# A change to a kernel

A Trainium2 kernel in Tile. Each change is traced through the code before it is run; then its result is given, and at the end why.

## The inputs

From the reference program:

~~~python
D_MODEL = 2048
BATCH = 1
SEQ = 256
DEPTH = 2
LRU_WIDTH = D_MODEL // 2
LRU_HEADS = 4
LRU_BLOCK = LRU_WIDTH // LRU_HEADS
CONV_WIDTH = 4
LRU_C = 8.0
HGRN_WIDTH = D_MODEL // 2
HGRN_EXPAND = 128
HGRN_HEADS = HGRN_WIDTH // HGRN_EXPAND
HGRN_HEAD_V = HGRN_WIDTH // HGRN_HEADS
HGRN_CHUNK = 64
ATTN_HEADS = 16
HEAD_DIM = D_MODEL // ATTN_HEADS
ROPE_DIM = HEAD_DIM // 4
ROPE_THETA = 500000.0
DILATED_GROUPS = ((128, 1), (512, 4), (2048, 16))
DSWA_BLOCK = 128
D_FF = 4 * D_MODEL
NORM_EPS = 1e-6
N_EVEN = (DEPTH + 1) // 2
N_ODD = DEPTH // 2
IN_SPLITS = (LRU_WIDTH, 2 * LRU_WIDTH, 2 * LRU_WIDTH + HGRN_WIDTH,
             2 * LRU_WIDTH + 2 * HGRN_WIDTH, 2 * LRU_WIDTH + 3 * HGRN_WIDTH)
IN_COLS = 2 * LRU_WIDTH + 4 * HGRN_WIDTH
kernel_name = 'hybrid_rglru_hgrn2_dilated_swa'
F32 = jnp.float32
~~~

## The kernel

This version passes the check below. Parts that the changes do not touch are left out, as marked.

~~~python
import math
from contextlib import ExitStack
import numpy as np
import concourse.bass as bass
import concourse.tile as tile
from concourse import mybir
from concourse._compat import with_exitstack
F32 = mybir.dt.float32
F32R = mybir.dt.float32r
BF16 = mybir.dt.bfloat16
I32 = mybir.dt.int32
I8 = mybir.dt.int8
AF = mybir.ActivationFunctionType
OP = mybir.AluOpType
AX = mybir.AxisListType
PSUM = bass.MemoryType.PSUM
P = 128
S = 256
D = 2048
KB = D // P
EPS = 1e-6
LEVELS = (1, 2, 4, 8, 16, 32, 64)
NLEV = len(LEVELS)
COLS = {}
# ... lines 25 to 30 left out
NCOL = _at
TC_ID, TC_LNC, TC_FREQ = 0, 128, 512
NTAB = 528
@with_exitstack
def trunk_kernel(ctx, tc, head, x, xtok, xback, cols, tab, masks, pos, fin, w_in, w_gate, w_out, w_qkv, w_o, w1, w2, out):
    nc = tc.nc
    pool = lambda name, bufs=1, **kw: ctx.enter_context(tc.tile_pool(name=name, bufs=bufs, **kw))
    nc.alloc_sbuf_tensor("arena", [P, RING * 2048], F32, side="right")
    base = nc.sbuf_top
    place = lambda name, dtype, n: nc.alloc_sbuf_tensor_at(f"{name}{n}", [P, 2048], dtype, offset=base + n * 8192)[:, :]
    ring = [(place("raw", F32, n), place("low", F32R, n)) for n in range(RING)]
    cst = pool("cst")
    act = pool("act")
    whi = pool("whi", 3)
    tmp = pool("tmp", 2)
    mixers = ExitStack()
    pmm = pool("pmm", 3, space=PSUM)
    psc = pool("psc", 1, space=PSUM)
    stream = lambda: tc.high_priority(offset=PRIO)
    urgent = lambda: tc.high_priority(offset=URGENT)
    class InOrder:
        on = False
        def __init__(self, engine):
            self.engine, self.last = engine, []
        def __getattr__(self, name):
            call = getattr(self.engine, name)
            def issue(*args, **kw):
                i = call(*args, **kw)
                if InOrder.on:
                    self.last = [after(i, self.last)]
                return i
            setattr(self, name, issue)
            return issue
    V, A, T = InOrder(nc.vector), InOrder(nc.scalar), nc.tensor
    xall = act.tile([P, KB * S], F32, name="xall")
    xres = xall.rearrange("p (j d) -> p j d", j=2)
    bufa = act.tile([P, KB, 2 * S], F32R, name="bufa")
    class Chunks:
        def __init__(self):
            self.tiles = [act.tile([P, 4, 2 * S], F32R, name=f"bufb{n}") for n in range(4)]
        def __getitem__(self, at):
            k = at[1]
            if isinstance(k, slice):
                n = k.start // 4
                k = slice(k.start - 4 * n, k.stop - 4 * n)
            else:
                n, k = divmod(k, 4)
            return self.tiles[n][(at[0], k) + tuple(at[2:])]
    bufb = Chunks()
    openers = ExitStack()
    opening = openers.enter_context(tc.tile_pool(name="opening", bufs=1))
    head_in = opening.tile([P, 8 * (S + 512) + P], F32, name="both_in")
# ... lines 83 to 85 left out
    x_in = opening.tile([P, 8, S], F32, name="x_in")
    units = []
    made = {}
    loads, casts = [], []
    def plan(src, n):
        units.extend((src, i) for i in range(n))
    wider = lambda src, i: src is w1 and i % 16 == 8 and i != 8
    order_of = lambda src, i: ORDERS[3 if wider(src, i) else 0 if src is w1 and i not in (0, 64) or src is w_o and not i
                                     else 2 if src is w2 and i == 120 else 1]
    def plan2(src, i):
        for what, u in order_of(src, i):
            units.append((src, None if u is None else i + u, what, i))
    for g, step in enumerate(ORDER.split()):
        if step[0] == "G":
            units.append((w_gate, int(step[1])))
        else:
            units.extend((w_in, 4 * PLACE[step] + i) for i in range(4))
    units.extend((w_out, 4 * n + g) for n in range(2) for g in (2, 3, 0, 1))
    plan2(w_out, 8)
# ... lines 105 to 114 left out
    at = [0, 0, 4]
    users = [-1] * RING
    def slot(user):
        assert users[0] < at[1]
        users[:] = users[1:] + [user]
        ring.append(ring.pop(0))
        return ring[-1]
    seeds = []
    class Weights:
        def __init__(self, raw, step=2048, lo=None):
            self.raw = raw and raw[0]
            self.hi = whi.tile([P, 2048], F32R, name="hi")
            self.lo = (lo or raw)[1]
            for at in range(0, 2048, step) if step else ():
                self.split(at, step)
        def split(self, at, n, w=None):
            h, l = self.part(at, n)
            if w is None:
                w = self.raw[:, at:at + n]
            elif len(w.shape) > 2:
                h, l = (t.rearrange("p (k c) -> p k c", c=512) for t in (h, l))
            casts[:] = [after(A.copy(h, w), seeds + casts)]
            def low():
                i = V.tensor_tensor(l, w, h.bitcast(F32), OP.subtract)
                self.ins = getattr(i, "ins", i)
            if InOrder.on and ticks:
                lows.append(low)
            else:
                low()
        def part(self, at, n):
            return self.hi[:, at:at + n], self.lo[:, at:at + n]
    def fetch():
        u = at[0]
        if u >= len(units):
            return
        at[0] += 1
        src, i = units[u][:2]
        while at[2] <= u:
            reserve()
        with stream():
            held.update(have.pop(u))
            if len(units[u]) > 2:
                combine(u, *units[u])
                return
            made[u] = Weights(held["w"], 2048 if src is w_in else 1024)
    held, have, queue = {}, {}, []
    def needed(u):
        what, then = ((units[v][2:3] or (None,))[0] if v < len(units) else None for v in (u, u + 1))
        return {"t1": 2, "e2": 2, "e3": 0}.get(what, 1) + (then == "t2")
    def reserve():
        u = at[2]
        if u >= len(units):
            return
        at[2] += 1
        got = have[u] = {}
        src, i, what, i0 = (units[u] + (None, None))[:4]
        def load(name, j, home=None, user=u):
            got[name] = slot(user) if home is None else (home.tile([P, 2048], F32, name="bufb2" if home is act else name),)
            queue[:] = [after(nc.sync.dma_start(got[name][0], src[j]), queue)]
            return queue
        with stream():
            if what is None:
                loads[:] = load("w", i)
            elif what == "t1":
                load("t1", i, both)
                load("a", i0, None, next(v for v in range(u, len(units)) if units[v][2] == "a"))
            elif what == "e2":
                load(what, i, None, next(v for v in range(u, len(units)) if units[v][2] == "e3"))
            elif what in ("n", "d"):
                load(what, i)
            elif what == "e1":
                load("e1", i, act)
            if what is not None and what[0] in "te" and what != "e3":
                got["lo"] = slot(u)
            if u + 1 < len(units) and units[u + 1][2:3] == ("t2",):
                load("c", i0 + 5, None, u + 2)
    turned_h = []
    first_sum = []
    def combine(u, src, i, what, i0):
        def add(to, x, y):
            return V.tensor_tensor(held[to][0], held[x][0], held[y][0], OP.add)
        if what == "t1":
            held["s"] = (both.tile([P, 2048], F32, name="s"),)
            i = add("s", "a", "t1")
            first_sum[:] = [after(i, [])]
            if src is w_qkv and i0 == 8:
                after(i, [made[u - 1].ins.name])
        def make(step=2048):
            if what[0] == "e":
                make_more(u, src, what, i0)
                return
            made[u] = Weights(held[{"t1": "s", "t2": "s", "t3": "t1", "t4": "s"}.get(what, what)], step,
                              held["lo"] if what[0] == "t" else None)
        if what == "n" and src is w2 and i0 % 16 == 0 and i == i0 + 6:
            make()
            for name in turned_h:
                tc.add_manual_dep(made[u].ins, name, NOSYNC, reason="order on one engine")
            return
        ahead = units[u + 1][2:3] if u + 1 < len(units) else ()
        if ahead == ("t2",):
            nc.gpsimd.dma_start(held["t1"][0], src[i0 + 5], accum_op=OP.add)
            if (src is w2 and (i0 == LATE_SUM or i0 % 16 == 0)) or (src is w1 and i0 == 64):
                make()
                after(add("s", "s", "c"), [made[u].ins.name])
                return
            add("s", "s", "c")
        make()
        if what == "c":
            nc.gpsimd.dma_start(held["s"][0], src[i0 + 1], accum_op=OP.add)
    def make_more(u, src, what, i0):
        made[u] = Weights(None, 0, held["e2" if what == "e3" else "lo"])
        more, = held["e1"]
        sums_, other = more[:, :1024], more[:, 1024:]
        if what == "e1":
            made[u].split(0, 1024, sums_)
            V.tensor_tensor(sums_, sums_, other, OP.add)
            made[u].split(1024, 1024, sums_)
            nc.gpsimd.dma_start(other, src[i0 + 6][:, :1024], accum_op=OP.add)
        elif what == "e2":
            raw = held["e2"][0]
            V.tensor_tensor(sums_, sums_, raw[:, :1024], OP.add)
            made[u].split(1024, 1024, raw[:, :1024])
            made[u].split(0, 1024, sums_)
            nc.gpsimd.dma_start(sums_, src[i0 + 6][:, 1024:], accum_op=OP.add)
        elif what == "e3":
            made[u].split(0, 1024, other)
            made[u].split(1024, 1024, held["e2"][0][:, 1024:])
        else:
            made[u].split(0, 1024, sums_)
    def fetch_first():
        for u in range(4):
            at[0] += 1
            if u < 2:
                made[u] = Weights(None, 0, slot(u))
                m = u + 1
                for k in range(4 * u, 4 * u + 4, m):
                    piece = slice(at_head(k), at_head(k + m) if k else S + 512 + KB)
                    nc.sync.dma_start(head_in[:, piece], head[:, piece])
                    for i in range(k, k + m):
                        args = (bufa[:, i], block_in(i)[:, :S], gains0[:, i:i + 1])
                        if i:
                            split_to(*args)
                        else:
                            V.tensor_scalar(bufa[:, 0, :S], block_in(0)[:, :S], gains0[:, :1], None, op0=OP.mult)
                        made[u].split((i - 4 * u) * 512, 512, block_in(i)[:, None, S:])
                        if not i:
                            low_to(*args)
                continue
            src, i = units[u]
            made[u] = Weights(slot(u), 0)
            r = made[u].raw
            nc.sync.dma_start(x_in[:, 4 * u - 8:4 * u - 4], x[:, 4 * u - 8:4 * u - 4])
            n = 1024 if u == 2 else 2048
            for m in range(0, 2048, n):
                nc.sync.dma_start(r[:, m:m + n], src[i][:, m:m + n])
            step = 1 if u == 2 else 2
            for m in range(0, 4, step):
                for k in range(4 * u + m, 4 * u + m + step):
                    args = (bufa[:, k], x_in[:, k - 8], gains0[:, k:k + 1])
                    after(high_to(*args), casts if u == 3 else ())
                    low_to(*args)
                made[u].split(512 * m, 512 * step)
    ticks, lanes, lows = [], {}, []
    def settle():
        with stream():
            while lows:
                lows.pop(0)()
    def unit(src, i):
        settle()
        u = at[1]
        assert units[u][0] is src and units[u][1] in (None, i), (u, i)
        at[1] += 1
        if u + 2 >= at[0]:
            fetch()
        while (src is not w_in and at[2] < len(units) and at[2] <= u + (3 if units[at[2]][0] is w_out else 5)
               and users[needed(at[2]) - 1] < u):
            reserve()
        return made.pop(u)
    chain = []
    def mm(*args, **kw):
        chain[:] = [after(T.matmul(*args, **kw), chain)]
    def turn(out_, in_):
        chain[:] = [after(T.transpose(out_, in_, ident), chain)]
    later, turns, steps = [], [], []
    def flush(due=None):
        todo = later[:due]
        del later[:due]
        for f in todo:
            f()
    def turn_some(age=2):
        for t in turns:
            t[0] += 1
        for _ in range(2):
            if turns and turns[0][0] >= age:
                turns.pop(0)[1]()
    def after(ins, names):
        ins = getattr(ins, "ins", ins)
        for n in names:
            tc.add_manual_dep(ins, n, NOSYNC, reason="order on one engine")
        return ins.name
    tables = {AF.Exp: 0, AF.Tanh: 0, AF.Sigmoid: 1, AF.Sqrt: 2, AF.Sin: 3, AF.Abs_reciprocal_sqrt: 4}
    luts = {"kind": None, "now": [], "before": []}
    spare = cst.tile([P, 1], F32, name="spare")
    def lut(out_, in_, func, **kw):
        i = A.activation(out_, in_, func, **kw)
        if luts["kind"] != tables[func]:
            luts.update(kind=tables[func], before=luts["now"], now=[])
        luts["now"].append(after(i, luts["now"][:1] or luts["before"]))
        return i
    def direct(p, w, jobs):
        for blk, mov, first, last in jobs:
            h, l = w.part(blk * P, P)
            mm(p, h, mov[:, :S], start=first, stop=False)
            mm(p, h, mov[:, S:], start=False, stop=False)
            mm(p, l, mov[:, :S], start=False, stop=last)
    def split_to(dst, src, gain=None):
        if gain is None:
            h, l = dst[..., :S], dst[..., S:]
            A.copy(h, src)
            V.tensor_tensor(l, src, h.bitcast(F32), OP.subtract)
        else:
            high_to(dst, src, gain)
            low_to(dst, src, gain)
    def high_to(dst, src, gain):
        return A.activation(dst[:, :S], src, AF.Copy, scale=gain)
    def low_to(dst, src, gain):
        V.scalar_tensor_tensor(dst[:, S:], src, gain, dst[:, :S].bitcast(F32), op0=OP.mult, op1=OP.subtract)
    c_ = cst.tile([P, NCOL + 34], F32, name="c_")[:, :NCOL]
    col = lambda n, i=0, w=1: c_[:, COLS[n][0] + i:COLS[n][0] + i + w]
    ones = tmp.tile([P, ONES], F32, name="nr", bufs=1)[:, :P]
    V.memset(ones, 1.0)
    lut(spare, ones[:, :1], AF.Exp)
    warm = psc.tile([P, P], F32, name="po", bufs=1)
    for _ in range(WARM):
        T.matmul(warm, ones, ones, start=True, stop=True)
    with tc.high_priority():
        fetch_first()
        nc.sync.dma_start(c_, cols)
    opened = [made[3].ins.name]
    tab_ = cst.tile([P, NTAB], F32, name="tab_")
    msk = cst.tile([P, NLEV + 2, P], I8, name="msk")
    ident = tab_[:, TC_ID:TC_ID + P]
    lnc = tab_[:, TC_LNC:TC_LNC + 384]
    epsc = cst.tile([P, 1], F32, name="epsc")
    V.memset(epsc, EPS)
    class Norm:
        def __init__(self, next=True):
            self.next = next
            self.ss = tmp.tile([P, 2, 4], F32, name="ss", bufs=2)
        def add(self, j, n, at=0, m=512, to=None):
            q = tmp.tile([P, S], F32, name="z").bitcast(BF16)
            A.activation(q[:, :m], xres[:, j, n * 512 + at:n * 512 + at + m], AF.Square,
                         accum_out=self.ss[:, j, n:n + 1] if to is None else to)
        def mean(self):
            m = tmp.tile([P, 2], F32, name="nm2", bufs=2)
            V.tensor_reduce(m, self.ss, AX.X, OP.add)
            V.tensor_scalar(m, m, 1.0 / D, EPS, op0=OP.mult, op1=OP.add)
            return m
        def inv_mean(self):
            m = self.mean()
            V.reciprocal(m, m)
            return m
    def rstd(nrm):
        r = tmp.tile([P, 2], F32, name="nr2", bufs=2)
        rsqrt(r, nrm.mean(), 2)
        return r
    def rsqrt(r, v, n):
        t = tmp.tile([P, n], F32, name=f"rs{n}", bufs=2)
        V.tensor_scalar(t.bitcast(I32), v.bitcast(I32), 1, None, op0=OP.logical_shift_right)
        V.tensor_scalar(r.bitcast(I32), t.bitcast(I32), -1.0, float(0x5F3759DF), op0=OP.mult, op1=OP.add)
        for _ in range(3):
            V.tensor_tensor(t, r, r, OP.mult)
            V.scalar_tensor_tensor(t, t, -0.5, v, op0=OP.mult, op1=OP.mult)
            V.scalar_tensor_tensor(r, t, 1.5, r, op0=OP.add, op1=OP.mult)
    def tokens(src, i0, mov, kgs=(0, 1, 2, 3), by_k=False, behind=(), then=()):
        ps = [pmm.tile([P, 512], F32, name="p") for _ in range(2)]
        for g in kgs:
            w = unit(src, i0 + g)
            opens, ends = g == kgs[0], g == kgs[-1]
            hi, lo = ([t[:, i * 512:i * 512 + 512] for i in range(4)] for t in (w.hi, w.lo))
            xs = lambda i, j, at=0: mov[:, 4 * g + i, at + j * P:at + j * P + P]
            if by_k:
                for i in range(4):
                    if ends and i == 1:
                        chain.extend(behind)
                    if src is w_in and not ends:
                        parts = [(j, *p) for p in ((0, hi[i]), (S, hi[i]), (0, lo[i])) for j in range(2)]
                    else:
                        parts = [(j, *p) for j in range(2) for p in ((0, hi[i]), (0, lo[i]), (S, hi[i]))]
                        if opens and not i:
                            parts.insert(1, parts.pop(3))
                    for n, (j, at_, w_) in enumerate(parts):
                        mm(ps[j], xs(i, j, at_), w_, start=opens and not i and at_ == 0 and w_ is hi[0],
                           stop=ends and i == 3 and not any(p[0] == j for p in parts[n + 1:]))
                    if i % 2 and ticks:
                        tick(ticks.pop(0))
            else:
                for j in range(2):
                    if ends and not j:
                        chain.extend(behind)
                    parts = [(i, *p) for i in range(4) for p in ((0, hi[i]), (S, hi[i]))]
                    parts += [(i, 0, lo[i]) for i in range(4)]
                    for n, (i, at_, w_) in enumerate(parts):
                        mm(ps[j], xs(i, j, at_), w_, start=opens and not n, stop=ends and n == 11)
                    if ticks:
                        tick(ticks.pop(0))
# ... lines 421 to 426 left out
    def tick(which):
        for name in which.strip("."):
            if name not in "ab":
                settle()
            with urgent():
                while lanes[name] and next(lanes[name][0], True):
                    lanes[name].pop(0)
        settle()
    def tokens_group(step, rt=None, by_k=False, behind=()):
        ticks[:] = TICKS.get(step, "").split()
        ps = tokens(w_in, 4 * PLACE[step], bufa, by_k=by_k)
        v = vgs.tile([P, 2, 512], F32, name="tk", bufs=7)
        with urgent():
            for j in range(2):
                after(A.activation(v[:, j], ps[j], AF.Copy, scale=1.0 if rt is None else rt[:, j:j + 1]), behind)
        return v
    openers.close()
    vgs = mixers.enter_context(tc.tile_pool(name="vgs", bufs=1))
    wk = mixers.enter_context(tc.tile_pool(name="wk", bufs=2))
    fetch()
    halfs = [after(nc.sync.dma_start(xres[:, 0], xtok[:, 0]), loads)]
    m = tmp.tile([P, 2], F32, name="nm2", bufs=2)
    squares = act.tile([P, 8, S], F32, name="bufb3")
    def square(j):
        q = squares[:, 4 * j:4 * j + 4].rearrange("p m s -> p (m s)").bitcast(BF16)
        return after(A.activation(q, xres[:, j], AF.Square, accum_out=m[:, j:j + 1]), casts[-1:] if j else [])
# ... lines 453 to 459 left out
    rt = tmp.tile([P, 2], F32, name="nr2", bufs=2)
# ... lines 461 to 463 left out
    sp = cst.tile([P, 8], F32, name="sp")
    lam = col("lam", 0, 8)
    e1 = cst.tile([P, 8], F32, name="e1")
    e2 = cst.tile([P, 8], F32, name="e2")
    e3 = cst.tile([P, 8], F32, name="e3")
    after(V.scalar_tensor_tensor(e1, lam, -1.0, lam, op0=OP.mult, op1=OP.min), opened)
    lut(e1, e1, AF.Exp)
    V.tensor_scalar(e2, e1, 2.0, None, op0=OP.add)
# ... lines 472 to 480 left out
    V.scalar_tensor_tensor(sp, e3, 2.0, sp, op0=OP.mult, op1=OP.add)
    sp8 = cst.tile([P, 8], F32, name="sp8")
    V.tensor_scalar(sp8, sp, -8.0, None, op0=OP.mult)
    sp4 = cst.tile([P, 8], F32, name="sp4")
    V.tensor_scalar(sp4, sp, -4.0, None, op0=OP.mult)
    lb = cst.tile([P, 8], F32, name="lb")
    omlb = cst.tile([P, 8], F32, name="omlb")
    ex = cst.tile([P, 24], F32, name="ex")
# ... lines 489 to 500 left out
    def rotary():
        room = wk.tile([P, 128], F32, name="room", bufs=1)
# ... lines 503 to 505 left out
        cosT, sinT = (cst.tile([P, 2, 32], F32, name=name) for name in ("cosT", "sinT"))
# ... lines 507 to 510 left out
        MAGIC = 12582912.0
        V.tensor_scalar(cos, ang, 1.0 / (2.0 * math.pi), None, op0=OP.mult)
        V.tensor_scalar(cos, cos, MAGIC, None, op0=OP.add)
        V.tensor_scalar(cos, cos, MAGIC, None, op0=OP.subtract)
# ... lines 515 to 519 left out
        PI = float(np.nextafter(np.float32(math.pi), np.float32(0)))
# ... lines 521 to 533 left out
    def turned(name, tiles, at, back=False):
        p = psc.tile([P, 2, S], F32, name=name, bufs=2 if name == "pl" else 1)
        for i, (z, m) in enumerate(zip(tiles, at)):
            for j in range(2):
                to = p[:, i, j * P:j * P + P]
                turn(to[:, ::-1] if back and j else to, z[:, j, m * P:m * P + P])
        return p
    def hgrn(c2):
        g, at = c2 // 2, 2 * (c2 % 2)
        bank = "pt" if at else "pd"
        heads = (2 * c2, 2 * c2 + 1)
        slot = 2048 * (c2 % 2)
# ... lines 546 to 563 left out
        kc = wk.tile([P, 2, P], F32, name="kc", bufs=2)
        def gather(c):
            pairs_ = lambda t: t.rearrange("p h (n two c) -> p h n two c", two=2, c=c)
            for j in range(2):
                A.copy(pairs_(kc)[:, :, :, j], pairs_(keys[j])[:, :, :, j])
        yield
        st = wk.tile([P, 2, 3, P], F32, name="st", bufs=2)
        own = st[:, :, :2]
        V.tensor_tensor(own, queries, view(qk, 2 * S, (S, 2), (P - 2 * S, 2), (1, P)), OP.mult)
        high, low = (bufb.tiles[2][:, at + part].rearrange("p (h j s) -> p h j s", h=2, j=2) for part in range(2))
# ... lines 574 to 578 left out
        near = wk.tile([P, 2, 2, P], F32R, name="near", bufs=2)
# ... lines 580 to 584 left out
        while True:
            yield
            if c == 1:
                pd = psc.tile([P, 2, 2, P], F32, name=bank, bufs=1)
            pl = psc.tile([P, 2, P], F32, name="pl", bufs=2)
# ... lines 590 to 621 left out
        po = psc.tile([P, 2, 2, P], F32, name=bank, bufs=1)
# ... lines 623 to 627 left out
        if not at:
            roots[g] = wk.tile([P, 8], F32, name="hs", bufs=2)
        o = wk.tile([P, 2, 2, P], F32, name="ho", bufs=4)
# ... lines 631 to 637 left out
    def finish(g, half):
        if not half:
            hs = roots[g]
            V.tensor_scalar(hs, hs, 1.0 / P, EPS, op0=OP.mult, op1=OP.add)
            roots[g] = wk.tile([P, 8], F32, name="hr", bufs=2)
# ... lines 643 to 645 left out
        for at in pair_:
            o, z = outs[4 * g + at], done[f"g{g}"][:, :, at * P:at * P + P]
            s = tmp.tile([P, S], F32, name="z").rearrange("p (j c) -> p j c", j=2)
# ... lines 649 to 655 left out
        if g and not half:
            bufb.tiles[3] = act.tile([P, 4, 2 * S], F32R, name="bufb3")
        for step in (high_to, low_to):
# ... lines 659 to 661 left out
    xc = wk.tile([P, 8, S], F32, name="xc", bufs=1)
    ones_r = wk.tile([P, P], F32R, name="ones_r", bufs=1)
    A.activation(ones_r, ident, AF.Identity, scale=0.0, bias=1.0)
    def lru_in(n, half):
        b0 = 4 * n + 2 * half
        p = turned("po", [done[f"x{n}"]] * 2, (2 * half, 2 * half + 1), back=True)
        for i in range(2):
            b = b0 + i
            A.activation(xc[:, b], p[:, i], AF.Identity, bias=col("conv_b", b), scale=col("conv_w", 24 + b))
            for t in range(3):
                V.scalar_tensor_tensor(xc[:, b, 3 - t:], p[:, i, :S - 3 + t], col("conv_w", 8 * t + b),
                                       xc[:, b, 3 - t:], op0=OP.mult, op1=OP.add)
            yield
        split_to(bufb[:, b0:b0 + 2], xc[:, b0:b0 + 2])
        yield
    def lru_gates(gp):
        w = unit(w_gate, gp)
        room = rooms[gp] = act.tile([P, 8, S], F32, name="bufb3")
        for m in range(4):
            b = 4 * gp + m
            p = psc.tile([P, 512], F32, name="pl", bufs=2) if m % 2 else pmm.tile([P, 512], F32, name="p")
            for gate in range(2):
                direct(p[:, gate * S:gate * S + S], w,
                       [(gate * 8 + 2 * m + k, bufb[:, (b // 2) * 2 + k], k == 0, k == 1) for k in range(2)])
            with urgent():
                for gate, bname in enumerate(("b_a", "b_i")):
                    lut(room[:, 4 * gate + m], p[:, gate * S:gate * S + S], AF.Sigmoid, bias=col(bname, b))
# ... lines 689 to 709 left out
    def lru_gelu(n):
        y = done[f"y{n}"]
        q = outs[f"y{n}"] = vgs.tile([P, 2, 512], F32, name="tk", bufs=7)
        for j in range(2):
            A.activation(q[:, j], y[:, j], AF.Square, scale=math.sqrt(0.044715))
            V.scalar_tensor_tensor(q[:, j], q[:, j], 1.0, y[:, j], op0=OP.add, op1=OP.mult)
            lut(q[:, j], q[:, j], AF.Sigmoid, scale=2.0 * math.sqrt(2.0 / math.pi))
            V.tensor_tensor(y[:, j], y[:, j], q[:, j], OP.mult)
            yield
    def lru_out(n, half):
        b0 = 4 * n + 2 * half
        p = turned("pt" if half else "pd", [done[f"y{n}"]] * 2, (2 * half, 2 * half + 1), back=True)
        z = outs[f"y{n}"][:, half].rearrange("p (i s) -> p i s", i=2)
        V.tensor_tensor(z, p, xc[:, b0:b0 + 2], OP.mult)
        split_to(bufb[:, b0:b0 + 2], z)
        yield
    def reload():
        for j in range(2):
            nc.sync.dma_start(xres[:, j], xtok[:, j])
# ... lines 729 to 734 left out
    for step in ORDER.split()[1:]:
# ... lines 736 to 741 left out
    both = formx = pair = formh = None
    pairs = ExitStack()
    def open_pairs(layer):
        pool_ = pairs.enter_context(tc.tile_pool(name=f"pair{layer}", bufs=1))
        return pool_, pool_.tile([P, 4, 2, 512], F32R, name="formh")
    def close_mixers():
        nonlocal both, formx, pair, formh
        mixers.close()
        both = ctx.enter_context(tc.tile_pool(name="both", bufs=1))
        formx = both.tile([P, 4, 2, 512], F32R, name="formx")
        pair, formh = open_pairs(0)
# ... lines 753 to 755 left out
    def split_part(dst, at, src):
        h, l = dst[:, at:at + P], dst[:, S + at:S + at + P]
        A.copy(h, src)
        V.tensor_tensor(l, src, h.bitcast(F32), OP.subtract)
    def part_forms(f, k, m, at, src):
        hi, lo = (f[:, k:k + m, h].rearrange("p m (f c) -> p m f c", f=4)[:, :, at] for h in range(2))
        A.copy(hi, src)
        V.tensor_tensor(lo, src, hi.bitcast(F32), OP.subtract)
    def combos(s1, s2, s3, s4, a11, a21, a12, a22):
        V.tensor_tensor(s1, a21, a22, OP.subtract)
        V.tensor_tensor(s3, a11, a21, OP.subtract)
        V.tensor_tensor(s2, s1, a11, OP.subtract)
        V.tensor_tensor(s4, a12, s2, OP.add)
    def add_res(ps, n, nrm, scale=None):
        at = slice(n * 512, n * 512 + 512)
        with urgent():
            for j in range(2):
                V.scalar_tensor_tensor(xres[:, j, at], ps[j], 1.0 if scale is None else scale[:, j:j + 1],
                                       xres[:, j, at], op0=OP.mult, op1=OP.add)
                if nrm:
                    nrm.add(j, n)
    def to_features(n, gname, forms=None):
        def work(half):
            k = 4 * n + 2 * half
            with urgent():
                p = psc.tile([P, 2, S], F32, name="pl", bufs=2)
# ... lines 782 to 788 left out
                z = pair.tile([P, 2, 2, P], F32, name="y4" if half else "y21")
# ... lines 790 to 800 left out
    def mixed_forms(m):
        z = pair.tile([P, 2, 2, P], F32, name="y1", bufs=2)
        b = bufb[:, 2 * m:2 * m + 2].bitcast(F32)
        V.tensor_tensor(z.rearrange("p i j c -> p i (j c)"), b[..., :S], b[..., S:], OP.add)
        a11, a21, a12, a22 = (z[:, i, j] for i in range(2) for j in range(2))
        combos(a22, a11, a21, a12, a11, a21, a12, a22)
        part_forms(formh, m, 1, slice(0, 4), z.rearrange("p i j (one c) -> p one (i j) c", one=1))
    def more_forms(m):
        z = pair.tile([P, 2, 2, P], F32, name="y1", bufs=2)
        b = bufa[:, 8 + 2 * m:10 + 2 * m].bitcast(F32)
        V.tensor_tensor(z.rearrange("p i j c -> p i (j c)"), b[..., :S], b[..., S:], OP.add)
        a11, a21, a12, a22 = (z[:, i, j] for i in range(2) for j in range(2))
        combos(a22, a11, a21, a12, a11, a21, a12, a22)
        src = z.rearrange("p i j c -> p (i j) c")
        homes = [(bufb.tiles[n][:, 0:4:2], src[:, 2 * n:2 * n + 2]) for n in range(2)] if m else [(bufa[:, 0:8:2], src)]
        for home, v in homes:
            A.copy(home[..., P:S], v)
        for home, v in homes:
            V.tensor_tensor(home[..., S + P:], v, home[..., P:S].bitcast(F32), OP.subtract)
    def out_project(src, gname, kgs=None):
        nrm = Norm()
        if src is w_out:
            for n in range(2):
                then = (((), (), (0,), (1,)), ((2,), (3,), (), ()))[n]
                add_res(tokens(src, 4 * n, bufb, kgs, then=then), n, nrm)
                to_features(n, gname, formx)
            second(0, 2, nrm, 1.0, -1.0, lambda n: to_features(n, gname, None), None, src)
        else:
            for n0 in (0, 2):
                second(0, n0, nrm, 1.0, -1.0, lambda n, n0=n0: to_features(n, gname, None if n0 else formh), None, src)
        return nrm
    def blocks(src, i0, n0, mov, forms, events, final):
# ... lines 833 to 841 left out
        alpha, delta, gamma = (pmm.tile([P, 512], F32, name="p") for _ in range(3))
        beta = psc.tile([P, 512], F32, name=("pd" if i0 % 16 else "pt") if src is w_qkv else "po" if n0 else "pt" if src is w_o else "pd", bufs=1)
        bank = {"a": beta, "t1": alpha, "t2": beta, "c": alpha, "t3": beta, "d": gamma, "t4": beta}
        sums = {(0, 0): gamma, (0, 1): beta, (1, 0): alpha, (1, 1): delta}
        opened = []
        def more(f, i):
            home = bufb if i else bufa
            return [home[:, 2 * f, at:at + P] for at in (P, S + P)]
        extra = {"e1": ((alpha, 1024, lambda i: more(3, i)), (beta, 0, lambda i: plain(0, 8 + 2 * i))),
                 "e2": ((alpha, 1024, lambda i: more(2, i)), (beta, 0, lambda i: more(0, i))),
                 "e3": ((beta, 0, lambda i: more(1, i)), (gamma, 1024, lambda i: plain(0, 9 + 2 * i))),
                 "e4": ((beta, 0, lambda i: plain(1, 9 + 2 * i)),)}
        def times(bank, w, get, at=0, m=512, out_=None, terms=4):
            out_ = bank if out_ is None else out_
            parts = [(i, k, 0) for i in range(terms) for k in range(2)] + [(i, 0, 1) for i in range(terms)]
            for n, (i, k, low) in enumerate(parts):
                mm(out_, get(i)[k], w.part(i * 512 + at, m)[low], start=not any(b is bank for b in opened),
                   stop=n == 3 * terms - 1, skip_group_check=True)
                opened.append(bank)
        def seed(to, bank):
            with urgent():
                seeds[:] = [after(A.copy(to, bank), [])]
            opened.append(to)
# ... lines 865 to 868 left out
        def finish_sums(m):
            for at in ((n, j) for n in range(2) for j in range(2)):
                if ends[at] == m:
                    final(*at, sums[at])
        for m, (what, u) in enumerate(order):
# ... lines 874 to 878 left out
            elif what == "t4" and src is w2 and i0 + 4 * n0 == 120:
                times(beta, w, side[what], 0, S, beta[:, :S])
                final(0, 1, beta)
                rest = psc.tile([P, 512], F32, name="pt", bufs=1)
# ... lines 883 to 907 left out
    def to_h(n, tiles):
        def work():
            ps = []
            turned_h.clear()
            for y in tiles:
                ps.append(psc.tile([P, 4, P], F32, name="pl", bufs=2))
# ... lines 914 to 933 left out
    def first(i0, n0):
        keep, tiles = {}, {}
        def u2(bank):
            with urgent():
                keep["y2"] = pair.tile([P, 512], F32, name="y2")
                A.copy(keep["y2"], bank)
        def relu2(n, j, y, src):
            A.activation(y, src, AF.Relu)
            A.activation(y, y, AF.Square)
            tiles[n, j] = y
            if (n, 1 - j) in tiles:
                to_h(n0 + n, (tiles[n, 0], tiles[n, 1]))
        def u3(bank):
            with urgent():
                y = keep["y4"]
                V.tensor_tensor(y, y, bank, OP.subtract)
                relu2(1, 1, y, y)
        def final(n, j, bank):
            with urgent():
                if (n, j) == (1, 1):
                    keep["y4"] = pair.tile([P, 512], F32, name="y4")
                    A.copy(keep["y4"], bank)
                elif not n:
                    y = pair.tile([P, 512], F32, name="y21" if j else "y1", bufs=1 if j else 2)
                    relu2(0, j, y, bank)
                else:
                    y = keep["y2"]
                    V.tensor_tensor(y, bank, y, OP.subtract)
                    relu2(n, j, y, y)
        blocks(w1, i0, n0, bufa, formx, {"t2": u2, "t3": u3}, final)
        if n0:
            bufb.tiles[2] = act.tile([P, 4, 2 * S], F32R, name="bufb2")
    def second(i0, n0, nrm, r2, r2n, done, gains, src=w2):
        def to_x(bank, j, n, r, last):
            at = slice(n * 512, n * 512 + 512)
            with urgent():
                r = r if isinstance(r, float) else r[:, j:j + 1]
                V.scalar_tensor_tensor(xres[:, j, at], bank, r, xres[:, j, at], op0=OP.mult, op1=OP.add)
                if nrm and last:
                    nrm.add(j, n, 0, S if ending and (j, n) == (1, LAST) else 512)
        ending = nrm and not nrm.next
        ends = {}
        def rest(bank):
            x_ = xres[:, 1, LAST * 512 + S:LAST * 512 + 512]
            with urgent():
                V.scalar_tensor_tensor(x_, bank, r2[:, 1:2], x_, op0=OP.mult, op1=OP.add)
                q = tmp.tile([P, S], F32, name="z")
                V.scalar_tensor_tensor(q, x_, 1.0, x_, op0=OP.mult, op1=OP.mult, accum_out=nrm.rest)
        if ending and n0:
            nrm.rest = tmp.tile([P, 2], F32, name="r2n", bufs=2)[:, :1]
            ends["rest"] = rest
        def u2(bank):
            to_x(bank, 0, n0 + 1, r2n, False)
            if gains:
                gains()
        def u3(bank):
            to_x(bank, 1, n0 + 1, r2n, True)
            done(n0 + 1)
# ... lines 992 to 995 left out
    def mlp(layer, nrm, nxt, gname):
        fing = []
        def gains():
            for n, name in enumerate(("y1", "y1", "y2", "y4")):
                fing.append(pair.tile([P, 512], F32, name=name, bufs=2 if n < 2 else 1))
                nc.gpsimd.dma_start(fing[n], bass.AP(tensor=fin.tensor, offset=fin.offset + 512 * n,
                                                     ap=[[0, P], [1, 512]]))
        r2 = nrm.inv_mean()
        r2n = tmp.tile([P, 2], F32, name="r2n", bufs=2)
# ... lines 1005 to 1008 left out
        for q in range(4):
            ends = nxt if q == 3 else None
            def done(n):
# ... lines 1012 to 1015 left out
                elif n != LAST:
                    def gain(n=n, at=slice(n * 512, n * 512 + 512)):
                        for j in range(2):
                            V.tensor_tensor(xres[:, j, at], xres[:, j, at], fing[n], OP.mult)
# ... lines 1020 to 1033 left out
    vgs = mixers.enter_context(tc.tile_pool(name="vgs1", bufs=1))
    wk = mixers.enter_context(tc.tile_pool(name="wk2", bufs=2))
    def rope(t):
        t = t.rearrange("p j (h d) -> p j h d", d=P)
        a = tmp.tile([P, S], F32, name="z").rearrange("p (j h d) -> p j h d", j=2, h=4)
        cos, sin = (angles[name][:, :, None, :] for name in ("cos", "sin"))
        for half in range(2):
            at, other = (slice(16 * h, 16 * h + 16) for h in (half, 1 - half))
            V.tensor_tensor(a[..., at], t[..., other], sin[..., at].to_broadcast([P, 2, 4, 16]), OP.mult)
        t = t[..., :32]
        V.tensor_tensor(t, t, cos.to_broadcast([P, 2, 4, 32]), OP.mult)
        V.tensor_tensor(t, t, a, OP.add)
    def other_forms():
        part_forms(formx, 0, 4, slice(1, 3), sums.rearrange("p m (f c) -> p m f c", f=4)[:, :, 1:3])
    def columns(i0, name, bufs, turned=False, behind=lambda: None):
        v = vgs.tile([P, 2, 2, 512], F32, name=name, bufs=bufs)
        early = i0 == 0
        def hold(n, j, bank, scale=True):
            with urgent():
                if scale:
                    A.activation(v[:, j, n], bank, AF.Copy, scale=rt[:, j:j + 1])
                else:
                    A.copy(v[:, j, n], bank)
        def add(j, bank, r, op):
            with urgent():
                if early:
                    args = (v[:, j, 1], bank) if j else (bank, v[:, j, 1])
                    i = V.tensor_tensor(v[:, j, 1], *args, OP.subtract)
                    A.activation(v[:, j, 1], v[:, j, 1], AF.Copy, scale=rt[:, j:j + 1])
                else:
                    i = V.scalar_tensor_tensor(v[:, j, 1], bank, r[:, j:j + 1], v[:, j, 1], op0=OP.mult, op1=op)
                lastv[:] = [after(i, [])]
        def final(n, j, bank):
            if (n, j) == (1, 0):
                add(0, bank, rt, OP.subtract)
            else:
                hold(n, j, bank, not (early and n))
# ... lines 1071 to 1078 left out
    def attend(hd, z):
        qk = room[:, hd % 3]
        q, k = qk[:, :S], qk[:, S:]
        at = slice((hd % 4) * P, (hd % 4) * P + P)
        def turned():
            with urgent():
                p = psc.tile([P, 512], F32, name="pl", bufs=2)
                for n in range(2):
                    for j in range(2):
                        turn(p[:, n * S + j * P:n * S + j * P + P], z[:, j, n, at])
                A.copy(qk, p)
        def scores():
            with urgent():
                ps_ = psc.tile([P, 384], F32, name="pl", bufs=2)
                mm(ps_[:, :P], q[:, :P], k[:, :P], start=True, stop=True)
                mm(ps_[:, P:], q[:, P:], k, start=True, stop=True)
                s = wk.tile([P, 384], F32, name="as", bufs=2)
                V.scalar_tensor_tensor(s, ps_, P ** -0.5, lnc, op0=OP.mult, op1=OP.add)
                nm = wk.tile([P, 2], F32, name="nm", bufs=2)
                ll = wk.tile([P, 2], F32, name="ll", bufs=2)
# ... lines 1099 to 1106 left out
        def weights():
            s = made_s.pop(hd)
            with urgent():
                pt = psc.tile([P, 384], F32, name="pl", bufs=2)
# ... lines 1111 to 1114 left out
                else:
                    if hd % 4 == 0:
                        held_t[hd // 4] = vgs.tile([P, 4, 512], F32, name="qk", bufs=2)
# ... lines 1118 to 1120 left out
        def mixed(name="po", bufs=1):
            vg, st = vgroups[hd // 8], made_t.pop(hd)
            if hd == 8:
                bufb.tiles[2] = act.tile([P, 4, 2 * S], F32R, name="bufb2")
            if hd == 12:
                bufb.tiles[3] = act.tile([P, 4, 2 * S], F32R, name="bufb3")
            vs = slice((hd % 8) * P, (hd % 8) * P + P)
            with urgent():
                po = psc.tile([P, S], F32, name=name, bufs=bufs)
# ... lines 1130 to 1145 left out
    room = act.tile([P, 4, 512], F32, name="bufb3")
    sums = act.tile([P, 4, 2 * S], F32, name="bufb2")
    with urgent():
        rt = rstd(nx1)
        rtn = tmp.tile([P, 2], F32, name="r2n", bufs=2)
# ... lines 1151 to 1166 left out
    def handover():
        nonlocal pair, formh
        mixers.close()
        pair, formh = open_pairs(1)
# ... lines 1171 to 1179 left out
    with urgent():
        for j in range(2):
            m = tmp.tile([P, 1], F32, name="fm", bufs=2)
            r = tmp.tile([P, 1], F32, name="fr", bufs=2)
            t = tmp.tile([P, 1], F32, name="ft", bufs=2)
# ... lines 1185 to 1193 left out
            h = tmp.tile([P, 2], F32, name="nr2", bufs=2)[:, :1]
# ... lines 1195 to 1199 left out
        for j in range(2):
            def scale(e, n, at=0, w=512, gain=False):
                x_ = xres[:, j, n * 512 + at:n * 512 + at + w]
                if gain:
                    V.scalar_tensor_tensor(x_, x_, rr[j], fing[n][:, at:at + w], op0=OP.mult, op1=OP.mult)
                elif e is A:
                    A.activation(x_, x_, AF.Copy, scale=rr[j])
                else:
                    V.tensor_scalar(x_, x_, rr[j], None, op0=OP.mult)
            def store(e, first, last):
                at = slice(first, last)
                e.dma_start(out[:, j, at], xres[:, j, at])
# ... lines 1212 to 1229 left out
LAST = 2
LATE_SUM = 56
PRIO = 150
RING = 6
URGENT = 400
ORDER = "v0 x0 x1 q0 G0 f0 q1 f1 G1 v1 g0 y0 g1 y1"
TICKS = {
# ... lines 1237 to 1248 left out
PLACE = {step: n for n, step in enumerate(step for step in ORDER.split() if step[0] != "G")}
WARM = 10
ONES = 240
PLACES = ((2, 3, 5, 6), (2, 5, 8, 9), (3, 7, 10, 11), (4, 9, 12, 13))
LAST_HEAD = (4, 8, 11, 13)
LINE = 64
SCRATCH = 4096
_A = (("t1", 4), ("a", 0))
_B = (("t2", 5), ("c", None))
_C = (("t3", None), ("d", 1), ("n", 2), ("t4", None), ("n", 3))
_E = (("e1", 2),) + _A + (("n", 7), ("e2", 6)) + _B + (("e3", None), ("t3", None), ("d", 1), ("e4", None), ("n", 3), ("t4", None))
ORDERS = (_A + (("n", 6),) + _B + (("n", 7),) + _C, _A + (("n", 7),) + _B + (("n", 6),) + _C,
          _A + (("n", 7),) + _B + (("n", 6), ("t3", None), ("d", 1), ("n", 2), ("n", 3), ("t4", None)),
          _E)
NOSYNC = mybir.DependencyInfo(mybir.DependencyClass.NoSync, mybir.DependencyReason.DATA)
# ... lines 1264 to 1285 left out
PAIRED = (0, 2, 4, 6, 1, 3, 5, 7) + tuple(range(8, KB))
# ... lines 1287 to 1289 left out
    def toks(w, order=range(KB)):
        b = n(w).reshape(KB, P, -1)[list(order)].reshape(4, 4, P, w.shape[1] // 512, 512)
        return b.transpose(3, 0, 2, 1, 4).reshape(-1, P, 2048)
# ... lines 1293 to 1298 left out
    w_in = [toks(wi[:, at:at + 512]) for at in ("xyqfvg".index(step[0]) * 1024 + int(step[1]) * 512 for step in PLACE)]
    def gate(w):
        return n(w).reshape(2, 2, 2, P, 2, P).transpose(0, 3, 1, 4, 2, 5).reshape(2, P, 8, P)
# ... lines 1302 to 1308 left out
    def by_rows(t):
        t = t.reshape(16, P, 4, 512).copy()
        both = np.stack([t[10], t[14]], axis=1)
        t[10], t[14] = (both[:, ::1 - 2 * k, k::2].reshape(P, 4, 512) for k in range(2))
        return t.reshape(16, P, 2048)
# ... lines 1314 to 1335 left out
def kernel(**inputs):
# ... lines 1337 to 1341 left out
    for name, a in _layout(inputs).items():
        arrays[f"in_{name}"] = a
        args.append(nc.dram_tensor(f"in_{name}", a.shape, mybir.dt.from_np(a.dtype), kind="ExternalInput").ap())
    args.append(nc.dram_tensor("out_0", (P, 2, D), F32, kind="ExternalOutput").ap())
# ... lines 1346 to 1351 left out
~~~

## The check

Each version is built for the chip and then run in the instruction-level simulator with its race detector on. The run must end, and the outputs must be finite and agree with the reference within bounds. A version can fail by a data race, a semaphore race, a deadlock, NaN or inf, wrong values, a read of memory that it has not written, or a refusal by the build. The simulator fills memory that was never written with NaN and refuses most reads of bytes that still belong to an earlier tile. Tile gives a tile its slot at its first write; tiles of one tag take their slots in the order in which the code first writes them, while other ready work may be reordered; a deadlock over slots is found when the kernel is built. The race detector takes semaphore waits and drains, with what follows from them, as order. Queue order serves between TensorE's matmuls and transposes, except in the row-tile case below; on another engine it does not order a compute instruction's write after an earlier compute instruction's read, whatever the distance. It also counts as data races, when nothing orders them, two engines on one PSUM bank and 32-partition quadrant, reads included; two matmuls from different row tiles of one tiling mode into one bank and quadrant; and two Pool instructions in which different Q7 cores both read or both write the same 16 partitions, the cores being counted from each operand's start partition. A wait on an engine's compute instruction covers its earlier compute instructions. Most reads of SBUF or PSUM bytes last written under another tensor's name are refused, padding included.

## Change 1, to the kernel above

~~~diff
--- before.py
+++ after.py
@@ -37,8 +37,17 @@
     pool = lambda name, bufs=1, **kw: ctx.enter_context(tc.tile_pool(name=name, bufs=bufs, **kw))
     nc.alloc_sbuf_tensor("arena", [P, RING * 2048], F32, side="right")
     base = nc.sbuf_top
-    place = lambda name, dtype, n: nc.alloc_sbuf_tensor_at(f"{name}{n}", [P, 2048], dtype, offset=base + n * 8192)[:, :]
-    ring = [(place("raw", F32, n), place("low", F32R, n)) for n in range(RING)]
+    class Slot:
+        def __init__(self, n):
+            def place(name, dtype, at=0, m=2048):
+                return nc.alloc_sbuf_tensor_at(f"{name}{n}", [P, m], dtype, offset=base + n * 8192 + 4 * at)[:, :]
+            self.raw, self.low = place("raw", F32), place("low", F32R)
+            self.raws, self.lows = ([place(f"{name}{h}_", dtype, 1024 * h, 1024) for h in range(2)]
+                                    for name, dtype in (("raw", F32), ("low", F32R)))
+    def cut(whole, halves, at, n):
+        h = at // 1024
+        return whole[:, at:at + n] if n > 1024 else halves[h][:, at - 1024 * h:at - 1024 * h + n]
+    ring = [Slot(n) for n in range(RING)]
     cst = pool("cst")
     act = pool("act")
     whi = pool("whi", 3)
@@ -122,15 +131,15 @@
     seeds = []
     class Weights:
         def __init__(self, raw, step=2048, lo=None):
-            self.raw = raw and raw[0]
+            self.raw, self.halved = raw, step != 2048
             self.hi = whi.tile([P, 2048], F32R, name="hi")
-            self.lo = (lo or raw)[1]
+            self.lo = lo or raw
             for at in range(0, 2048, step) if step else ():
                 self.split(at, step)
         def split(self, at, n, w=None):
             h, l = self.part(at, n)
             if w is None:
-                w = self.raw[:, at:at + n]
+                w = cut(self.raw.raw, self.raw.raws, at, n)
             elif len(w.shape) > 2:
                 h, l = (t.rearrange("p (k c) -> p k c", c=512) for t in (h, l))
             casts[:] = [after(A.copy(h, w), seeds + casts)]
@@ -142,7 +151,9 @@
             else:
                 low()
         def part(self, at, n):
-            return self.hi[:, at:at + n], self.lo[:, at:at + n]
+            if self.halved:
+                return self.hi[:, at:at + n], cut(self.lo.low, self.lo.lows, at, n)
+            return self.hi[:, at:at + n], self.lo.low[:, at:at + n]
     def fetch():
         u = at[0]
         if u >= len(units):
@@ -169,8 +180,8 @@
         got = have[u] = {}
         src, i, what, i0 = (units[u] + (None, None))[:4]
         def load(name, j, home=None, user=u):
-            got[name] = slot(user) if home is None else (home.tile([P, 2048], F32, name="bufb2" if home is act else name),)
-            queue[:] = [after(nc.sync.dma_start(got[name][0], src[j]), queue)]
+            got[name] = slot(user) if home is None else home.tile([P, 2048], F32, name="bufb2" if home is act else name)
+            queue[:] = [after(nc.sync.dma_start(got[name] if home else got[name].raw, src[j]), queue)]
             return queue
         with stream():
             if what is None:
@@ -192,9 +203,9 @@
     first_sum = []
     def combine(u, src, i, what, i0):
         def add(to, x, y):
-            return V.tensor_tensor(held[to][0], held[x][0], held[y][0], OP.add)
+            return V.tensor_tensor(*(held[n] if n in ("s", "t1") else held[n].raw for n in (to, x, y)), OP.add)
         if what == "t1":
-            held["s"] = (both.tile([P, 2048], F32, name="s"),)
+            held["s"] = both.tile([P, 2048], F32, name="s")
             i = add("s", "a", "t1")
             first_sum[:] = [after(i, [])]
             if src is w_qkv and i0 == 8:
@@ -203,8 +214,12 @@
             if what[0] == "e":
                 make_more(u, src, what, i0)
                 return
-            made[u] = Weights(held[{"t1": "s", "t2": "s", "t3": "t1", "t4": "s"}.get(what, what)], step,
-                              held["lo"] if what[0] == "t" else None)
+            if what[0] == "t":
+                made[u] = Weights(None, 0, held["lo"])
+                made[u].halved = False
+                made[u].split(0, 2048, held["t1" if what == "t3" else "s"])
+            else:
+                made[u] = Weights(held[what], step)
         if what == "n" and src is w2 and i0 % 16 == 0 and i == i0 + 6:
             make()
             for name in turned_h:
@@ -212,7 +227,7 @@
             return
         ahead = units[u + 1][2:3] if u + 1 < len(units) else ()
         if ahead == ("t2",):
-            nc.gpsimd.dma_start(held["t1"][0], src[i0 + 5], accum_op=OP.add)
+            nc.gpsimd.dma_start(held["t1"], src[i0 + 5], accum_op=OP.add)
             if (src is w2 and (i0 == LATE_SUM or i0 % 16 == 0)) or (src is w1 and i0 == 64):
                 make()
                 after(add("s", "s", "c"), [made[u].ins.name])
@@ -220,10 +235,10 @@
             add("s", "s", "c")
         make()
         if what == "c":
-            nc.gpsimd.dma_start(held["s"][0], src[i0 + 1], accum_op=OP.add)
+            nc.gpsimd.dma_start(held["s"], src[i0 + 1], accum_op=OP.add)
     def make_more(u, src, what, i0):
         made[u] = Weights(None, 0, held["e2" if what == "e3" else "lo"])
-        more, = held["e1"]
+        more = held["e1"]
         sums_, other = more[:, :1024], more[:, 1024:]
         if what == "e1":
             made[u].split(0, 1024, sums_)
@@ -231,14 +246,14 @@
             made[u].split(1024, 1024, sums_)
             nc.gpsimd.dma_start(other, src[i0 + 6][:, :1024], accum_op=OP.add)
         elif what == "e2":
-            raw = held["e2"][0]
-            V.tensor_tensor(sums_, sums_, raw[:, :1024], OP.add)
-            made[u].split(1024, 1024, raw[:, :1024])
+            raw = held["e2"].raws[0]
+            V.tensor_tensor(sums_, sums_, raw, OP.add)
+            made[u].split(1024, 1024, raw)
             made[u].split(0, 1024, sums_)
             nc.gpsimd.dma_start(sums_, src[i0 + 6][:, 1024:], accum_op=OP.add)
         elif what == "e3":
             made[u].split(0, 1024, other)
-            made[u].split(1024, 1024, held["e2"][0][:, 1024:])
+            made[u].split(1024, 1024, held["e2"].raws[1])
         else:
             made[u].split(0, 1024, sums_)
     def fetch_first():
@@ -261,12 +276,13 @@
                             low_to(*args)
                 continue
             src, i = units[u]
-            made[u] = Weights(slot(u), 0)
-            r = made[u].raw
+            raw = slot(u)
+            made[u] = Weights(raw, 0, slot(u) if u == 2 else None)
+            r = raw.raw
             nc.sync.dma_start(x_in[:, 4 * u - 8:4 * u - 4], x[:, 4 * u - 8:4 * u - 4])
             n = 1024 if u == 2 else 2048
             for m in range(0, 2048, n):
-                nc.sync.dma_start(r[:, m:m + n], src[i][:, m:m + n])
+                queue[:] = [after(nc.sync.dma_start(cut(r, raw.raws, m, n), src[i][:, m:m + n]), [])]
             step = 1 if u == 2 else 2
             for m in range(0, 4, step):
                 for k in range(4 * u + m, 4 * u + m + step):
@@ -391,7 +407,7 @@
         for g in kgs:
             w = unit(src, i0 + g)
             opens, ends = g == kgs[0], g == kgs[-1]
-            hi, lo = ([t[:, i * 512:i * 512 + 512] for i in range(4)] for t in (w.hi, w.lo))
+            hi, lo = zip(*(w.part(i * 512, 512) for i in range(4)))
             xs = lambda i, j, at=0: mov[:, 4 * g + i, at + j * P:at + j * P + P]
             if by_k:
                 for i in range(4):
~~~

### Trace

1. The hunks, in order.
- `Slot`: each ring slot n (8192 bytes a partition) keeps `raw{n}` and `low{n}` and gains four tensors over the same bytes: `raw0_{n}`, `raw1_{n}`, `low0_{n}`, `low1_{n}`, each [128, 1024], at byte offsets 0 and 4096. `cut` returns the whole tensor for `n > 1024`, else a half tensor.
- `Weights.__init__` and `split`: hold a `Slot`; `halved = step != 2048`; the raw read goes through `cut`.
- `part`: the low part goes through `cut` when `halved`.
- `load`: tuples dropped; the DMA writes `got[name].raw` or the pool tile.
- `add`: tiles for "s" and "t1", `.raw` for the rest.
- `make`: "t" units are built empty, `halved = False`, then one split of 2048.
- The `gpsimd` accumulating DMAs lose `[0]`.
- `make_more`: e2 reads `raws[0]`, e3 reads `raws[1]`.
- `fetch_first`: unit 2 takes a second slot for its low part; loads go through `cut`; `queue` is seeded.
- `tokens`: `hi, lo` come from `w.part(i * 512, 512)`.
No PSUM bank, pool tag or pool size changes.

2. Space and names. The new tensors lie inside the arena: slot 5's upper half starts at base + 40960 + 4096 and ends at base + 49152 = 6 × 8192. Names such as `raw0` and `raw0_0` differ. Offsets are multiples of 4, as the Trainium skill, "SBUF — State Buffer", requires for 4-byte elements. Nothing grows.

3. Slot accounting. Does the extra `slot(u)` trip `assert users[0] < at[1]`?
- `slot` pops the ring's head and returns it: unit 0 gets slot 0, unit 1 slot 1, unit 2 slot 2 (raw) and slot 3 (low), unit 3 slot 4. `at[1]` is 0 and `users[0]` is -1 on each call; `users` ends as [-1, 0, 1, 2, 2, 3].
- The `fetch()` after `openers.close()` reserves unit 4: `users[0]` = -1 < 0, slot 5; `users` = [0, 1, 2, 2, 3, 4]; `at[0]` = 5.
- `unit` fetches when `u + 2 >= at[0]`: first at u = 3, `at[1]` = 4, `users[0]` = 0. At u = 4: 1 < 5. At u = 5 and 6: 2 < 6, 2 < 7. Unit 9 takes unit 3's slot at u = 7.
- From `w_out` on, the look-ahead is guarded by `users[needed(at[2]) - 1] < u`.
The assertion holds in the printed lines. Lines 453 to 459, 729 to 734 and 736 to 741 are left out and any further fetch there is not traced.

4. Units 0 and 1. `Weights(None, 0, slot(u))` has step 0, so `halved` is true. `split((i - 4 * u) * 512, 512, ...)` writes through `cut` at 0, 512 (`low0_n` columns 0:512, 512:1024) and 1024, 1536 (`low1_n` the same columns). The source is `head_in`. `tokens` reads `w.part(i * 512, 512)`, the same four slices under the same names. Writer and reader agree, and the rearrange with `c=512` fits a 512-wide slice.

5. Unit 2. `n = 1024`: the loads at m = 0 and 1024 write `raw0_2` and `raw1_2`. `step = 1`: `split(512 * m, 512)` for m = 0..3 reads `raw0_2[0:512]`, `raw0_2[512:1024]`, `raw1_2[0:512]`, `raw1_2[512:1024]`. Each was written under that name. The low parts go to `low0_3` and `low1_3` and the matmuls read them there. This unit is consistent throughout.

6. Unit 3. Who writes the bytes under the name that is read?
- Load: `n = 2048`, one trip, `cut(r, raw.raws, 0, 2048)`; `2048 > 1024`, so the destination is `raw4[:, 0:2048]`.
- Split: `step = 2`, m = 0 and 2, `made[u].split(512 * m, 512 * step)`, that is `split(0, 1024)` and `split(1024, 1024)`.
- Inside: `w = cut(self.raw.raw, self.raw.raws, at, n)` with n = 1024. `n > 1024` is false, so `w` is `raw0_4[:, 0:1024]`, then `raw1_4[:, 0:1024]`.
- `A.copy(h, w)` then reads `raw0_4`. No instruction writes `raw0_4`; slot 4 is in its first use here. Its bytes were last written under `raw4`.
The check refuses most reads of bytes last written under another tensor's name. Before the change this read was `self.raw[:, at:at + n]`, the tensor the DMA wrote; the low tensor over the same bytes was read only after VectorE wrote it under its own name. The read stands as a fault on every schedule.

7. Could the same access show as a race instead? Should the copy run before the load lands, the bytes are unwritten, which is a read of memory never written. Should it run after, the name differs. Ordering between different names on one address range is needed by the ring itself: a load into `raw{n}` has to follow the matmuls that read `low{n}` of the previous user, and no printed line adds that wait by hand. How the builder draws that edge for the half tensors is not in the printed lines. A race report on `raw4` against `raw0_4` is therefore possible but less likely than the refused read.

8. The same mismatch further on.
- `fetch`: `Weights(held["w"], 2048 if src is w_in else 1024)`. Unit 4 is `w_in`: whole load, whole read `raw5`, `halved` false, consistent. `ORDER` puts G0 at unit 16: `load("w", i)` writes `.raw`, and the splits of 1024 read `raws[0]` and `raws[1]`. The fault recurs there, at G1, and at the eight plain `w_out` units.
- e2: `load(what, i, None, ...)` writes `.raw`; `held["e2"].raws[0]` is read by the add and the split; e3 reads `raws[1]`. Both are reads under a name with no writer.
All of these come after unit 3.

9. Combined units. "a", "c", "d", "n": whole load, `Weights(held[what], 2048)`, whole read and whole low part; names agree. `add("s", "a", "t1")` resolves to tile, `.raw`, tile; `add("s", "s", "c")` to tile, tile, `.raw`. For "t" units the source is `held["t1"]` for t3 and `held["s"]` for t1, t2, t4, matching the old table, and `halved = False` is set before the split, so `low{n}` is written and read whole. `made[u].ins` is still set in `low()`. In `times`, `w.part(i * 512 + at, m)` with m ≤ 512 and printed offsets 0 or 1024 stays inside one half; `direct` takes 128 columns at multiples of 128, likewise. Parts of `blocks` are left out.

10. The seeded `queue`. After `fetch_first` it holds unit 3's load; unit 4's load in `reserve` gets an order-only edge behind it on the sync engine. The edge points from a later-written DMA to an earlier one, and unit 3's load waits on no consumer, its slot being fresh. No cycle forms.

11. Weighing. The build should go through: space, alignment and the slot assertion hold. The first fault met is ScalarE's copy in unit 3's `split(0, 1024)`, which reads `raw0_4` over bytes loaded as `raw4`; it lies in the opening loads and does not depend on the schedule. The gate, `w_out` and e2/e3 reads repeat it later. A race report on the same bytes ranks second. The forecast is a refused read of memory holding another tensor's data.

Verdict before the run: it reads memory that it has not written, or goes out of bounds (chance of passing: 9 in 100).

### Result

The version read memory that it had not written, or went out of bounds.

~~~text
RuntimeError: Attempt to read data for sbuf tensor raw0_4_81 (id: 33) accessed memory that's potentially conflicting with
  - raw4_79 (line 43, id: 31)
~~~

## Trying a fix

Step 6 found it: raw4_79 holds unit 3's single load, raw0_4_81 is ScalarE's read. Step 8 lists the gate, w_out and e2/e3 repeats. The loads must write the halves that are read; reverting the reads would give up the halving.

~~~diff
--- before.py
+++ after.py
@@ -182,5 +182,10 @@
         def load(name, j, home=None, user=u):
             got[name] = slot(user) if home is None else home.tile([P, 2048], F32, name="bufb2" if home is act else name)
-            queue[:] = [after(nc.sync.dma_start(got[name] if home else got[name].raw, src[j]), queue)]
+            if name == "e2" or name == "w" and src is not w_in:
+                parts = [(got[name].raws[h], src[j][:, 1024 * h:1024 * h + 1024]) for h in range(2)]
+            else:
+                parts = [(got[name] if home else got[name].raw, src[j])]
+            for to, part in parts:
+                queue[:] = [after(nc.sync.dma_start(to, part), queue)]
             return queue
         with stream():
@@ -281,5 +286,5 @@
             r = raw.raw
             nc.sync.dma_start(x_in[:, 4 * u - 8:4 * u - 4], x[:, 4 * u - 8:4 * u - 4])
-            n = 1024 if u == 2 else 2048
+            n = 1024
             for m in range(0, 2048, n):
                 queue[:] = [after(nc.sync.dma_start(cut(r, raw.raws, m, n), src[i][:, m:m + n]), [])]
~~~

Every printed read of a raw half now has a DMA that writes the same half tensor, while w_in and the a, c, d and n loads stay whole like their reads. Slots and space are unchanged; each affected load becomes two DMAs in the same order chain. The risks are the gate array's shape, which rests on left-out layout lines, and an ordering fault between whole and half names when a ring slot is reused. A pass is more likely than not. Chance of passing: 72 in 100.

The patched version passed the check.

The run confirms that loads by halves satisfy the check; the patched version was not run on a chip. The patch cures the fault: each half read now has a DMA that writes that same half tensor. It gives up the single load for unit 3, the gate and `w_out` units and `e2`, and keeps the halving. Two phrases of the try are too wide. Units 2 and 3 are `w_in` units and load by halves, so only the `w_in` loads issued in `reserve` stay whole. The two half loads of unit 3 are not chained to each other either, because `fetch_first` calls `after` with an empty list; only the second one stays in `queue` for the next load. No run tested either hunk alone. The forecast's doubt about the gate array's shape rested on left-out lines, and the passing build settles it.

## Why change 1 failed

The case is decided by the check's rule that most reads of bytes last written under another tensor's name are refused. Before the change, `self.raw[:, at:at + n]` sliced the tensor that the DMA had written, so the width of a read never chose its name.

The bytes at that address are the right ones once the load lands. Whether a chip is harmed depends on whether the builder orders the copy after the load across names; the printed code does not settle it (not run).

The trace in hindsight. The forecast before the first run was right, and step 6 decided it. One detail of step 3 is loose: it starts the look-ahead at `w_out`, but `src is not w_in` also lets it run at the gate units, under the same guard, so its conclusion stands. Fetches in left-out lines were set aside there, and step 9 rested partly on the left-out `blocks`. The result settles step 7's doubt in that the refused read is met and not a race report. The later mismatches of step 8 were not reached in the failing run, and the patched version removes them along with the first. It keeps the extra slot and the seeded `queue` of steps 3 and 10.

To carry over. When a change lays half tensors over a whole tensor's bytes and a helper picks the name by width, compute the name for the load and for each read separately, with the boundary width put in. A load of 2048 followed by reads of 1024 resolves to different tensors.
